# A change to a kernel

A Trainium2 kernel in raw Bass. Each change is traced through the code before it is run; then its result is given, and at the end why.

## The inputs

From the reference program:

~~~python
D_MODEL = 1024
BATCH = 1
SEQ = 512
DEPTH = 1
DEC_BATCH = 1
DEC_SEQ = 1024
PAST_LEN = 128
HEAD_DIM = 64
N_HEADS = D_MODEL // HEAD_DIM
A_HEADS = N_HEADS // 2
A_KV_HEADS = 2
A_GROUP = A_HEADS // A_KV_HEADS
A_RADIUS = 128
B_HEADS = N_HEADS - A_HEADS
B_DILATIONS = ((128, 1), (512, 4), (2048, 16))
A_WIDTH = A_HEADS * HEAD_DIM
A_KV_WIDTH = A_KV_HEADS * HEAD_DIM
B_WIDTH = B_HEADS * HEAD_DIM
MIX_WIDTH = A_WIDTH + B_WIDTH
IN_WIDTH = A_WIDTH + 2 * A_KV_WIDTH + 3 * B_WIDTH
N_EXPERTS = 16
N_GROUPS = 4
EXPERTS_PER_GROUP = N_EXPERTS // N_GROUPS
TOP_K = 2
D_EXPERT = 256
D_SHARED = 256
DEEPNORM_ALPHA = (2 * DEPTH) ** 0.25
DEEPNORM_BETA = (8 * DEPTH) ** -0.25
LN_EPS = 1e-5
RMS_EPS = 1e-6
kernel_name = "hybrid_bidir_window_dilated_moe_encoder"
_drawn_inputs = setup_inputs
def setup_inputs(seed: int = 0) -> dict:
    key = jax.random.key(seed)
    ks = jax.random.split(key, 22)
    nrm = jax.random.normal
    f32 = jnp.float32
    col_scale = jnp.concatenate([
        jnp.ones((A_WIDTH + A_KV_WIDTH,), f32),
        jnp.full((A_KV_WIDTH,), DEEPNORM_BETA, f32),
        jnp.ones((2 * B_WIDTH,), f32),
        jnp.full((B_WIDTH,), DEEPNORM_BETA, f32)])
    return {
        "x_prompt": nrm(ks[0], (BATCH, SEQ, D_MODEL), f32),
        "x_sample": nrm(ks[1], (DEC_BATCH, DEC_SEQ, D_MODEL), f32),
        "w_in": nrm(ks[2], (DEPTH, D_MODEL, IN_WIDTH), f32) * D_MODEL ** -0.5 * col_scale,
        "sink_a": nrm(ks[3], (DEPTH, A_HEADS), f32),
        "norm_a": 1.0 + 0.02 * nrm(ks[4], (DEPTH, A_WIDTH), f32),
        "norm_b": 1.0 + 0.02 * nrm(ks[5], (DEPTH, B_WIDTH), f32),
        "w_out": nrm(ks[6], (DEPTH, MIX_WIDTH, D_MODEL), f32) * MIX_WIDTH ** -0.5 * DEEPNORM_BETA,
        "ln1_g": 1.0 + 0.02 * nrm(ks[7], (DEPTH, D_MODEL), f32),
        "ln1_b": 0.02 * nrm(ks[8], (DEPTH, D_MODEL), f32),
        "w_router": nrm(ks[9], (D_MODEL, N_EXPERTS), f32) * D_MODEL ** -0.5,
        "router_bias": 0.01 * nrm(ks[10], (N_EXPERTS,), f32),
        "w_gate": nrm(ks[11], (DEPTH, N_EXPERTS, D_MODEL, D_EXPERT), f32) * D_MODEL ** -0.5,
        "w_up": nrm(ks[12], (DEPTH, N_EXPERTS, D_MODEL, D_EXPERT), f32) * D_MODEL ** -0.5,
        "w_down": nrm(ks[13], (DEPTH, N_EXPERTS, D_EXPERT, D_MODEL), f32) * D_EXPERT ** -0.5 * DEEPNORM_BETA,
        "ws_gate": nrm(ks[14], (DEPTH, D_MODEL, D_SHARED), f32) * D_MODEL ** -0.5,
        "ws_up": nrm(ks[15], (DEPTH, D_MODEL, D_SHARED), f32) * D_MODEL ** -0.5,
        "ws_down": nrm(ks[16], (DEPTH, D_SHARED, D_MODEL), f32) * D_SHARED ** -0.5 * DEEPNORM_BETA,
        "ln2_g": 1.0 + 0.02 * nrm(ks[17], (DEPTH, D_MODEL), f32),
        "ln2_b": 0.02 * nrm(ks[18], (DEPTH, D_MODEL), f32),
    }
def setup_inputs(seed=0):
    import zlib
    import numpy as np
    out = dict(_drawn_inputs(seed))
    spreads = {}
    factors = {}
    for name, (base, spread) in spreads.items():
        noise = np.random.default_rng([zlib.crc32(name.encode()), seed]).standard_normal(out[name].shape)
        drawn = base * np.exp(spread * noise) if base else spread * noise
        out[name] = __import__('jax').numpy.asarray(drawn.astype(out[name].dtype))
    for name, factor in factors.items():
        out[name] = (out[name] * factor).astype(out[name].dtype)
    return out
~~~

## The kernel

This version passes the check below. Parts that the changes do not touch are left out, as marked.

~~~python
import numpy as np
import concourse.bass as bass
from concourse import mybir
from contextlib import ExitStack
FP32 = mybir.dt.float32
FP32R = mybir.dt.float32r
I32 = mybir.dt.int32
U32 = mybir.dt.uint32
ALU = mybir.AluOpType
ACT = mybir.ActivationFunctionType
AX = mybir.AxisListType
P = 128
D = 1024
KD = D // P
SEQS = ((0, 512), (512, 1024))
TOKENS = 1536
TILES = TOKENS // P
HD = 64
PAIRS = 4
OW = HD + 2
NE = 16
NGRP = 4
DE = 256
ALPHA = 2.0 ** 0.25
LN_EPS = 1e-5
# ... lines 26 to 28 left out
ST = 256
EARLY = 3
LATE = TOKENS // ST - EARLY
SLOT_TILES = (2 * TOKENS + NE * (ST - 1)) // ST // 2 * 2 + 2
MIN_PAIRS = 2 * TOKENS // ST // 2
COLS = SLOT_TILES * 2
# ... lines 35 to 37 left out
GT = 512
# ... lines 39 to 43 left out
OT_UNIT = 55
# ... lines 45 to 52 stand in the diff
    slopes = np.exp2(-8.0 * h / 16).astype(np.float32)
    p = np.arange(P)[:, None]
    hd8 = np.float32(8.0)
    def table(step, ok, slope, mult=None):
        t = -slope * np.abs(step).astype(np.float32)
# ... lines 58 to 68 left out
    tab_2 = np.stack([np.stack([table(4 * rel_2, mult2 > 0, slopes[1::2][2 * i + half], mult2)
                                for half in range(2)], 1) for i in range(PAIRS)])
    row = np.zeros((P, 512), np.float32)
    row[:, 0:128] = np.eye(P)
# ... lines 73 to 80 stand in the diff
                  tab_a, tab_1, tab_2, const, out):
# ... lines 82 to 88 stand in the diff
            return ctx.enter_context(nc.sbuf_tensor(name, list(shape), I32))
        def cut(tensor):
            at = [0]
            def take(*dims):
                n = int(np.prod(dims))
                v = tensor[:, at[0]:at[0] + n]
                at[0] += n
                assert at[0] <= tensor.shape[1], (tensor.name, at[0])
                if len(dims) == 2:
                    v = v.rearrange("p (a b) -> p a b", b=dims[1])
                if len(dims) == 3:
                    v = v.rearrange("p (a b c) -> p a b c", b=dims[1], c=dims[2])
                return v
# ... lines 102 to 112 stand in the diff
        rbias = take(NE)
        nsink = take(8)
# ... lines 115 to 120 stand in the diff
        gcol = take(2)
# ... lines 122 to 131 stand in the diff
        def whole(t, w):
# ... lines 133 to 135 left out
        RAW = 2 * D + KD * D
        with ExitStack() as phase:
# ... lines 138 to 171 left out
            zeros = take(256)
        with ExitStack() as phase:
# ... lines 174 to 179 left out
            with ExitStack() as part:
                part.enter_context(nc.sbuf_tensor("oT0_space", [P, OT0], FP32))
# ... lines 182 to 207 left out
        with ExitStack() as phase:
            phase.enter_context(nc.sbuf_tensor("xg2_space", [P, RAW + 8 * D], FP32))
            xg2 = split_pair(phase, "xgT2", KD * 2 * P)
        d_work = ctx.enter_context(nc.sbuf_tensor("d_work", [P, RAW + TILES * D], FP32))
        take, _ = cut(d_work)
        slab = take(2, D)
# ... lines 214 to 217 left out
        base = take(TILES, D)
        with ExitStack() as phase:
# ... lines 220 to 231 left out
            den = take(TILES)
# ... lines 233 to 236 left out
            cmpj = take(SLOT_TILES, NE)
            ej = take(SLOT_TILES)
# ... lines 239 to 244 stand in the diff
        h_hi, h_lo = split_pair(ctx, "hT", 2 * 512)
# ... lines 246 to 253 stand in the diff
        move(2048)
# ... lines 255 to 259 left out
        zsum, minus_mean, mean_32, zvar, rstd2 = (tri[:, TILES * c:TILES * c + TILES] for c in range(5))
        bank = [ctx.enter_context(nc.psum_tensor(f"bank{b}", [P, 512], FP32)) for b in range(8)]
        names = """id_loaded c_loaded x_ld0 x_ld1 xt_made xts_ready
            v_made v_ready vb_st0 vb_st1 proj_made proj_hi proj_ready dup_done dup_q ta_loaded t1_loaded t2_loaded
            v1_loaded v2_loaded qk_made biased exp_done pT_made pT_ready pv_made o_ready  steps_begun steps_late zeros_ready y_zeroed
            o_st0 o_st1 o_st2 wo_loaded wr_loaded ln1_loaded
            wv_ld0 wv_ld1 wv_ld2 wv_ld3 wv_ld4 wv_ld5 wv_ld6 wv_ld7 wv_hi wv_made xs_hi wraw_ld wq_hi wq_lo wo_hi wo_lo
# ... lines 267 to 277 stand in the diff
        for g in range(3):
            s0, L = SEQS[g > 0]
            for half in range(2):
                hp = slice(HD * half, HD * half + HD)
# ... lines 282 to 289 left out
        for g in range(3):
            s0, L = SEQS[g > 0]
            nb = L // P
            for half in range(2):
                hp = slice(HD * half, HD * half + HD)
                for t in range(4):
# ... lines 296 to 299 left out
                    rows = [(64 if m in (0, nb) else P) for m in (j, j + 1)]
# ... lines 301 to 314 left out
        BLOCKS = [(0, g) for g in range(3)] + [(k, g) for g in range(3) for k in (1, 2)]
# ... lines 316 to 324 left out
        PLAN = proj_plan([(0, 5), (6, 11), (12, 17), (18, 24), (25, 31), (33, 41), (42, 51), (52, 61), (62, 71)])
        PLAN_LAST = proj_plan([(0, 5), (6, 10), (11, 16), (17, 24), (25, 33), (35, 46)])
# ... lines 327 to 329 left out
        def splits(last):
            end = group_end(PLAN_LAST if last else PLAN)
# ... lines 332 to 336 left out
        LATE0 = EARLY + 6
# ... lines 338 to 345 left out
        def _(sp):
# ... lines 347 to 353 left out
            def wait(sem, value):
                sp.wait_ge(S[sem], value)
                if not isinstance(value, int):
                    sp.sem_inc(S["steps_begun"], 1)
# ... lines 358 to 399 left out
            def dup(n, what, g, slot, keys):
                wait("proj_ready", n + 1)
                cols = slice(GT * g, GT * g + GT)
                for half in range(2):
                    rows = slice(HD * half, HD * half + HD)
# ... lines 405 to 448 left out
            def store_o(b, i):
                kind, g = BLOCKS[b]
                wait("o_ready", i * 18 + 2 * b + 2)
                rows = o_d[GT * g:GT * g + GT, bass.ds(i * (2 * OW) + 2 * PAIRS * kind * OW, 2 * OW)]
                rows = rows.rearrange("(s r) e -> s r e", r=4) if kind == 2 else rows.rearrange("(t p) e -> p t e", p=P)
                sp.dma_start(rows, ost[b % 3].rearrange("p t h e -> p t (h e)")).then_inc(o_st[b % 3], 16)
# ... lines 455 to 467 stand in the diff
                else:
                    wait("qk_made", i * UNITS + 1)
                    dup(GROUPS * i + (PRE - 1), "q", 1, 1, None)
                load_v1(i)
                load_v2(i)
# ... lines 473 to 484 stand in the diff
                    sp.wait_ge(S["proj_made"], PRE + GROUPS * i + 3)
# ... lines 486 to 488 left out
                    sp.dma_start(raw_o[:, 4:8, :], w_out[512:1024].rearrange("(k p) n -> p k n", p=P))\
# ... lines 490 to 503 stand in the diff
                    store_o(3, i)
                    dup_pair(4, i)
                    store_o(4, i)
# ... lines 507 to 520 stand in the diff
                store_o(5, i)
# ... lines 522 to 530 left out
                if not last:
                    wait("qk_made", i * UNITS + 56)
                    dup_pair(7, i)
                store_o(7, i)
                if not last:
                    wait("biased", i * UNITS + 72)
# ... lines 537 to 545 left out
            wait("o_ready", 18 * PAIRS)
            sp.wait_ge(S["pT_ready"], UNITS * PAIRS)
            sp.dma_start(xr[:, 0, :], x_t[0]).then_inc(xr_ld[0], 16)
            def load_raw_gu(gate_w, up_w):
                sp.dma_start(raw_gu[:, :, 0:DE], gate_w.rearrange("(k p) f -> p k f", p=P)).then_inc(S["wg_ld"], 16)
                sp.dma_start(raw_gu[:, :, DE:2 * DE], up_w.rearrange("(k p) f -> p k f", p=P))\
                  .then_inc(S["wg_ld"], 16)
            def load_raw_d(w):
                sp.dma_start(raw_d, w.rearrange("(k p) n -> p k n", p=P)).then_inc(S["wd_ld"], 16)
# ... lines 555 to 577 left out
            x1_two = x1_d.rearrange("(q h p) d -> q p h d", h=2, p=P)
            for q in range(EARLY):
                for h in range(2):
                    sp.wait_ge(S[f"x1_st{h}"], 16 * (q + 1))
                if q == 1:
                    sp.wait_ge(S["op_made"], TILES)
# ... lines 584 to 592 stand in the diff
            load_raw_gu(w_gate[first], w_up[first])
            sp.wait_ge(S["table_ready"], 1)
            more = sp.value_load(more_i[0:1, 0:1], min_val=MIN_PAIRS - 2, max_val=SLOT_TILES // 2 - 2)
            def load_d(j):
                e = sp.value_load(ej_i[0:1, bass.ds(j, 1)], min_val=0, max_val=NE - 1)
                sp.wait_ge(S["wd_lo"], j * 4 + 4)
                load_raw_d(w_down[e])
            def load_gu(j):
                e = sp.value_load(ej_i[0:1, bass.ds(j, 1)], min_val=0, max_val=NE - 1)
                sp.wait_ge(S["wg_lo"], j * KD + KD)
                load_raw_gu(w_gate[e], w_up[e])
            with sp.Fori(0, more * 2 + 3) as j:
                load_gu(j + 1)
                load_d(j)
            wait("wg_lo", (more * 2 + 5) * KD)
# ... lines 608 to 615 stand in the diff
            load_late(0)
            load_d(more * 2 + 3)
            load_late(1)
            wait("wd_lo", more * 8 + 20)
            load_raw_d(ws_down)
            for n in range(2, LATE):
                load_late(n)
# ... lines 623 to 628 stand in the diff
                sp.dma_start(out_t[t], ob[:, t % 2, :]).then_inc(out_st[t % 2], 16)
# ... lines 630 to 632 left out
        def _(pe):
# ... lines 634 to 691 left out
            def qk(u, i, last):
                kind, half, q_hi, q_lo, k, n, tab, v = kinds[u]
# ... lines 694 to 702 left out
            def pT(u, i, last):
                kind, half, q_hi, q_lo, k, n, tab, v = kinds[u]
# ... lines 705 to 919 left out
            for t in range(TILES):
                rest = TILES - t
# ... lines 922 to 924 left out
            last.then_inc(S["cum_made"], 1)
            dgu(2, 0, 2)
            ddn(1, 1, 0, 1)
            pe.wait_ge(S["id_need"], 1)
# ... lines 929 to 932 left out
            last.then_inc(S["idm_made"], 1)
# ... lines 934 to 940 left out
            more = pe.value_load(more_i[0:1, 0:1], min_val=MIN_PAIRS - 2, max_val=SLOT_TILES // 2 - 2)
# ... lines 942 to 947 left out
            end = more * 2 + (EARLY + 4 + LATE - 1)
# ... lines 949 to 951 left out
        def _(act):
            def copy(o, i):
                return nc.scalar.activation(o, i, ACT.Copy)
            def two_banks(dst, banks, sem):
# ... lines 956 to 963 stand in the diff
                dst = xT[:, t // 4, 0, :, P * (t % 4):P * (t % 4) + P]
# ... lines 965 to 1028 left out
            def pair(i, last):
                end = group_end(PLAN_LAST if last else PLAN)
# ... lines 1031 to 1060 left out
            def squares(t, s, junk=bank[7][:]):
                act.wait_ge(S["merged"], t + 1)
                for h in range(2):
                    last = nc.scalar.activation(junk, om_of(t, s)[:, 512 * h:512 * h + 512], ACT.Square,
                                                scale=512 ** -0.5, accum_out=ssq[:, s, h:h + 1])
# ... lines 1066 to 1094 left out
            def xg_high(q, half, n, banks=bank[2:4]):
                act.wait_ge(S["xgT_made"], 2 * q + half + 1)
# ... lines 1097 to 1112 left out
            def gu_high(n_k, k, w):
                nc.scalar.activation(w[0][:, bass.ds(k * 512, 512)], raw_gu.rearrange("p k f -> p (k f)")
                                     [:, bass.ds(k * 512, 512)], ACT.Copy).then_inc(S["wg_hi"], 1)
# ... lines 1116 to 1120 left out
            act.wait_ge(S["o_ready"], 18 * PAIRS)
# ... lines 1122 to 1128 stand in the diff
            with act.Fori(0, TILES // 2 - 3) as i:
                for s in range(2):
                    c_step(2 * i + 4 + s, s, lambda d: True)
# ... lines 1132 to 1138 stand in the diff
                    act.wait_ge(S["idm_made"], 1)
                    act.wait_ge(S["table_ready"], 1)
                act.wait_ge(S["gx_made"], q - 1)
                for k in range(KD):
                    gu_high(0, k, w_gu[gu_slot(s, n)])
            def dn_split(q, n):
                if n == 0:
                    act.wait_ge(S["wd_ld"], 16)
                    act.wait_ge(S["res_done"], TILES)
                else:
                    act.wait_ge(S["wd_ld"], (q - (EARLY - 2)) * 16)
                    act.wait_ge(S["dx_made"], 2 * q)
                flat = raw_d.rearrange("p k n -> p (k n)")
                for c in range(4):
                    copy(wd_hi[:, 512 * c:512 * c + 512], flat[:, 512 * c:512 * c + 512]).then_inc(S["wd_hi"], 1)
            def y_rows(q, half):
# ... lines 1155 to 1180 stand in the diff
                    gu_split(q + 1, 1 - s, n + 1)
# ... lines 1182 to 1184 left out
                    x1t(TILES - 1, banks=bank[5:7])
# ... lines 1186 to 1200 stand in the diff
                    xg_high(q + 1, 0, n + 1)
                if n == LATE0:
# ... lines 1203 to 1205 left out
                if n == 0:
                    lg(TILES - 1)
# ... lines 1208 to 1217 stand in the diff
                if not last and not soon and n != EARLY - 1:
# ... lines 1219 to 1225 left out
                elif not last and not soon:
                    xg_high(q + 1, 1, n + 1)
                if EARLY <= n - 1 < LATE0 - 1:
# ... lines 1229 to 1235 stand in the diff
                nc.scalar.activation(minus_mean[:, c], zsum[:, c], ACT.Copy, scale=-1.0 / D)
                nc.scalar.activation(mean_32[:, c], zsum[:, c], ACT.Copy, scale=-1.0 / D / 32)
                act.drain()
                nc.scalar.activation(zjunk, base[:, t, :], ACT.Square, scale=1.0 / 32,
                                     bias=mean_32[:, c], accum_out=zvar[:, c]).then_inc(S["z_var"], 1)
# ... lines 1241 to 1248 left out
            more = act.value_load(more_i[0:1, 0:1], min_val=MIN_PAIRS - 2, max_val=SLOT_TILES // 2 - 2)
            with act.Fori(0, more) as i:
                d_step(2 * i + (EARLY + 3), 0, EARLY + 3)
                d_step(2 * i + (EARLY + 4), 1, EARLY + 4)
# ... lines 1253 to 1265 stand in the diff
            def xt(t):
# ... lines 1267 to 1296 left out
            def bias(u, i, last):
                kind, half, q_hi, q_lo, k, n, tab, v = kinds[u]
# ... lines 1299 to 1304 left out
                V.tensor_tensor_reduce(out=prob[:, u % 2, 0:n], in0=bank[u % 2][:, 0:n], in1=tab,
                                       scale=-(HD ** -0.5), scalar=BIG, op0=ALU.add, op1=ALU.min,
# ... lines 1307 to 1323 left out
            def pair(i, last):
                end = group_end(PLAN_LAST if last else PLAN)
# ... lines 1326 to 1458 left out
            def gu_split(q, s, n):
                flat = raw_gu.rearrange("p k f -> p (k f)")
                w_hi, w_lo = w_gu[gu_slot(s, n)]
                for k in range(KD):
                    w = slice(512 * k, 512 * k + 512)
                    dve.wait_ge(S["wg_hi"], (q - (EARLY - 1)) * KD + (k + 1))
                    V.tensor_tensor(w_lo[:, w], flat[:, w], plain(w_hi[:, w]), ALU.subtract)\
                     .then_inc(S["wg_lo"], 1)
            def dn_split(q, n):
                flat = raw_d.rearrange("p k n -> p (k n)")
                for c in range(4):
                    w = slice(512 * c, 512 * c + 512)
                    dve.wait_ge(S["wd_hi"], c + 1 if n == 0 else (q - (EARLY - 1)) * 4 + (c + 1))
                    V.tensor_tensor(wd_lo[:, w], flat[:, w], plain(wd_hi[:, w]), ALU.subtract)\
# ... lines 1473 to 1484 stand in the diff
                V.tensor_tensor(hx[:, s, :], sg[:, s, :], bank[1][:], ALU.mult).then_inc(S["hx_made"], 1)
            def h_low(q, s):
# ... lines 1487 to 1497 stand in the diff
                if n > LATE0 + 1:
                    add_shared(q - 2, EARLY + n - 2 - LATE0, 1)
                if EARLY <= n - 1 <= LATE0:
# ... lines 1501 to 1514 stand in the diff
                gated(q, s)
                if not last and not soon:
                    xg_low(q + 1, 0, n + 1)
# ... lines 1518 to 1523 stand in the diff
                n = val.shape[1] * val.shape[2] // 4
                v4, c4, r4_ = (a.rearrange("p t e -> p (t e)").rearrange("p (n f) -> p n f", f=4)
                               for a in (val, tmp, rk))
                V.tensor_copy(r4_, start.unsqueeze(1).to_broadcast([P, n, 4]))
# ... lines 1528 to 1548 left out
            def route_groups():
# ... lines 1550 to 1556 left out
                V.scalar_tensor_tensor(flat(msk[:, 0:TILES, :]).rearrange("p (n f) -> p n f", f=4),
                                       flat(grank).unsqueeze(2).to_broadcast([P, TILES * NGRP, 4]), 0.5,
                                       flat(rank).rearrange("p (n f) -> p n f", f=4),
                                       ALU.is_lt, ALU.mult).then_inc(S["cum_need"], 1)
                dve.drain()
                V.tensor_tensor(flat(msc), flat(msk[:, 0:TILES, :]), flat(score), ALU.mult)
                dve.drain()
# ... lines 1564 to 1569 stand in the diff
                V.tensor_copy(slot, bank[2][:, 0:TILES * NE].rearrange("p (t e) -> p t e", e=NE))\
                 .then_inc(S["cum_read"], 1)
                dve.drain()
                V.tensor_scalar(ntil_i[:], ntil_i[:], ST.bit_length() - 1, None, ALU.arith_shift_right)
# ... lines 1574 to 1587 left out
                V.tensor_scalar(ej_i[:], ej, float(NE - 1), None, ALU.min).then_inc(S["ej_ready"], 1)
# ... lines 1589 to 1610 left out
            def route_tables():
# ... lines 1612 to 1619 left out
                for h in range(2):
                    last = V.tensor_tensor(oneB[:, h::2, 0, :], oneB[:, h::2, 0, :],
                                           token_id.unsqueeze(2).to_broadcast([P, TILES, COLS]), ALU.mult)
# ... lines 1623 to 1630 stand in the diff
                    dve.wait_ge(S["ln2_loaded"], 32)
                dve.wait_ge(S["z_rstd"], t + 1)
                if t > 1:
                    dve.wait_ge(out_st[s], t // 2 * 16)
                dve.drain()
                V.scalar_tensor_tensor(zb, base[:, t, :], minus_mean[:, t:t + 1], ln2g, ALU.add, ALU.mult)
                dve.drain()
                V.scalar_tensor_tensor(ob[:, s, :], zb, rstd2[:, t:t + 1], ln2b, ALU.mult, ALU.add)\
                 .then_inc(S["fin_ready"], 1)
# ... lines 1640 to 1670 left out
            more = dve.value_load(more_i[0:1, 0:1], min_val=MIN_PAIRS - 2, max_val=SLOT_TILES // 2 - 2)
# ... lines 1672 to 1674 left out
            d_step(more * 2 + (EARLY + 3), 0, EARLY + 5)
            for n in range(LATE):
# ... lines 1677 to 1690 stand in the diff
            G = nc.gpsimd
            def rsqrt(dst, src, eps):
                G.tensor_tensor(dst, src, eps.to_broadcast([P, dst.shape[1]]), ALU.add)
                pool.drain()
                return G.tensor_tensor(dst, dst, minus_half.to_broadcast([P, dst.shape[1]]), ALU.pow)
            def c_step(t, s, ok, k=None):
# ... lines 1697 to 1699 left out
                if ok(-1):
                    pool.wait_ge(S["ln_var"], t)
                    rsqrt(rstd[:, 1 - s, :], mv[:, 1 - s, 1:2], eps_ln).then_inc(S["ln_rstd"], 1)
                if k is not None:
                    pool.wait_ge(S["wg_hi"], k + 1)
                    w = bass.ds(k * 512, 512)
                    G.tensor_tensor(gu1[1][:, w], raw_gu.rearrange("p k f -> p (k f)")[:, w],
                                    plain(gu1[0][:, w]), ALU.subtract).then_inc(S["wg_lo"], 1)
# ... lines 1708 to 1713 left out
                c_step(t, t % 2, lambda d, t=t: 0 <= t + d < TILES)
# ... lines 1715 to 1724 stand in the diff
                for h in range(2):
                    G.indirect_dma_start(out=xg[:, h, :], out_offset=None, in_=x1_d,
                                         in_offset=bass.IndirectOffsetOnAxis(ap=idc[:, h:h + 1].bitcast(U32),
                                                                             axis=0)).then_inc(S["g_ld"], 16)
# ... lines 1729 to 1780 stand in the diff
def kernel(**inputs):
# ... lines 1782 to 1800 left out
~~~

## The check

Each version is built for the chip and then run in the instruction-level simulator with its race detector on. The run must end, and the outputs must be finite and agree with the reference within bounds. A version can fail by a data race, a semaphore race, a deadlock, NaN or inf, wrong values, a read of memory that it has not written, or a refusal by the build. The simulator fills memory that was never written with NaN and refuses most reads of bytes that still belong to an earlier tile.

## Change 1, to the kernel above

~~~diff
--- before.py
+++ after.py
@@ -45,8 +45,6 @@
 OP_UNIT = 58
 OP_UNITS = 12
 OT0 = 10752
-ZERO_PARTS = 16
-ROWS = 4
 BIG = 3.0e38
 def constants():
     h = np.arange(1, 17, dtype=np.float32)
@@ -73,8 +71,9 @@
     row[:, 128:256] = np.arange(P)[:, None] < np.arange(P)[None, :]
     row[:, 256:384] = np.arange(P)[None, :]
     row[:, 384:384 + COLS] = np.arange(COLS)[None, :]
-    row[:, 440:440 + TILES] = np.arange(TILES)[None, :] * P + np.arange(P)[:, None]
+    row[:, 440:440 + TILES] = np.arange(TILES)[None, :] * P + np.arange(P)[:, None] - TOKENS
     row[:, 452:456] = 3 - np.arange(4)[None, :]
+    row[:, 456] = np.arange(P)
     return {"tab_a": tab_a, "tab_1": tab_1, "tab_2": tab_2, "const": row}
 def encoder_layer(nc, x, w_in, sink, norm_a, norm_b, w_out, ln1_g, ln1_b, w_router, router_bias,
                   w_gate, w_up, w_down, ws_gate, ws_up, ws_down, ln2_g, ln2_b,
@@ -82,7 +81,7 @@
     vb_d = nc.dram_tensor("vb_scratch", (TOKENS, 512), FP32, kind="Internal").ap()
     o_d = nc.dram_tensor("o_scratch", (TOKENS, 3 * PAIRS * 2 * OW), FP32, kind="Internal").ap()
     x1_d = nc.dram_tensor("x1_scratch", (TOKENS, D), FP32, kind="Internal").ap()
-    y_d = nc.dram_tensor("y_scratch", (SLOT_TILES * ST, D), FP32, kind="Internal").ap()
+    acc_d = nc.dram_tensor("acc_scratch", (TOKENS + P, D), FP32, kind="Internal").ap()
     ctx = ExitStack()
     with ctx:
         def isb(name, *shape):
@@ -102,11 +101,11 @@
             def move(word):
                 at[0] = word
             return take, move
-        keep = ctx.enter_context(nc.sbuf_tensor("keep", [P, 1088], FP32))
+        keep = ctx.enter_context(nc.sbuf_tensor("keep", [P, 1089], FP32))
         take, _ = cut(keep)
         cst = take(512)
         ident, tri, iota_p = cst[:, 0:128], cst[:, 128:256], cst[:, 256:384]
-        token_id, rank0 = cst[:, 440:440 + TILES], cst[:, 452:456]
+        token_id, rank0, row_p = cst[:, 440:440 + TILES], cst[:, 452:456], cst[:, 456:457]
         iota_j = cst[:, 384:384 + COLS]
         logits = take(TILES, NE)
         w_rt = take(KD, NE)
@@ -115,6 +114,7 @@
         gains = take(KD)
         minus_half = take(1)
         eps_ln = take(1)
+        eps_z = take(1)
         eps_rms = take(1)
         ones = take(P)
         gtab = take(COLS)
@@ -122,10 +122,12 @@
         two_i = isb("two_i", P, TILES, 2)
         rq_i = isb("rq_i", P, 2, TILES * 2)
         idtab = isb("idtab", P, COLS)
+        dsttab = isb("dsttab", P, COLS)
         ntil_i = isb("ntil_i", P, NE)
         ej_i = isb("ej_i", P, SLOT_TILES)
         more_i = isb("more_i", P, 2)
         idc = isb("idc", P, 2)
+        dstc = isb("dstc", P, 2)
         def split_pair(stack, name, words):
             return [stack.enter_context(nc.sbuf_tensor(name + part, [P, words], FP32R))
                     for part in ("_hi", "_lo")]
@@ -239,6 +241,7 @@
             rq = take(2, TILES * 2)
             oneB = take(2 * TILES, 2, COLS)
             oneA = take(2 * TILES, P)
+            spare = take(COLS)
         gu0 = split_pair(ctx, "w_gu0", GU)
         xg1 = split_pair(ctx, "xgT", KD * 2 * P)
         wd_hi, wd_lo = split_pair(ctx, "w_dn", 2 * D)
@@ -246,8 +249,6 @@
         xg = ctx.enter_context(nc.sbuf_tensor("xg", [P, 2, D], FP32))
         with ExitStack() as phase:
             xg3 = split_pair(phase, "xgT3", KD * 2 * P)
-            rbuf_t = phase.enter_context(nc.sbuf_tensor("rbuf", [P, ROWS * D], FP32))
-            rbuf = rbuf_t[:].rearrange("p (b d) -> p b d", d=D)
         gu1 = split_pair(ctx, "w_gu1", GU)
         w_gu = (gu0, gu1)
         take, move = cut(d_work)
@@ -267,11 +268,11 @@
             od_ld0 od_ld1 xr_ld0 xr_ld1 x1_st0 x1_st1 op_made res_done oT_made oT_hi oT_lo om_ready
             merge_need merge_exp merged squares rms_rstd ln_var ln_rstd x1_ready x1T_made x1T_ready
             lg_made lg_ready lgexp_done
-            rows_ld rows1_ld base_set wg_ld wd_ld wg_hi wg_lo wd_hi wd_lo xgT_made xg_hi xg_lo gx_made sg_ready
+            rows_ld rows1_ld base_ld acc_st acc_copied wg_ld wd_ld wg_hi wg_lo wd_hi wd_lo xgT_made xg_hi xg_lo gx_made sg_ready
             hx_made h_hi h_lo dx_made y_read0 y_read1 y_st0 y_st1
-            cum_need cum_made cum_read ej_ready id_need idm_made table_ready ids_col gathers_begun g_ld late_ld
-            gcol_ready ln2_loaded z_added z_var z_eps z_rstd fin_ready out_st0 out_st1""".split()
-        names += [f"e_add{t}" for t in range(TILES)] + [f"r_ld{b}" for b in range(ROWS)]
+            cum_need cum_made cum_read ej_ready id_need idm_made table_ready ids_col dst_col gathers_begun stores_begun g_ld late_ld
+            gcol_ready ln2_loaded z_var z_eps z_rstd fin_ready out_st0 out_st1""".split()
+        names += [f"acc_ld{t}" for t in range(TILES)]
         S = {n: ctx.enter_context(nc.semaphore(n)) for n in names}
         block = ctx.enter_context(nc.Block())
         kinds = []
@@ -455,13 +456,9 @@
             def dup_pair(n, i):
                 what, g, slot = PROJ[n]
                 dup(PRE + GROUPS * i + n, what, g, slot, KB)
-            def zero_y(n):
-                rest = (SLOT_TILES * ST - 2 * TOKENS) // ZERO_PARTS
-                sp.dma_start(y_d[bass.ds(n * rest + 2 * TOKENS, rest), :]
-                             .rearrange("(p a) (h d) -> p (a h) d", p=P, d=256),
-                             zeros.unsqueeze(1).to_broadcast([P, 4 * rest // P, 256]))\
-                  .then_inc(S["y_zeroed"], 16)
             sp.wait_ge(S["zeros_ready"], 1)
+            sp.dma_start(acc_d[TOKENS:TOKENS + P, :].rearrange("p (h d) -> p h d", d=256),
+                         zeros.unsqueeze(1).to_broadcast([P, 4, 256])).then_inc(S["y_zeroed"], 16)
             def pair(i, last):
                 if i == 0:
                     dup(PRE - 1, "k", 0, None, KB)
@@ -473,12 +470,10 @@
                 wait("qk_made", i * UNITS + 8)
                 dup_pair(0, i)
                 store_o(0, i)
-                zero_y(i * 4 + 0)
                 if not last:
                     load_kb(i + 1, 3 * i + 4)
                 dup_pair(1, i)
                 store_o(1, i)
-                zero_y(i * 4 + 1)
                 wait("qk_made", i * UNITS + 16)
                 dup_pair(2, i)
                 if last:
@@ -490,14 +485,10 @@
                       .then_inc(S["wo_loaded"], 16)
                 store_o(2, i)
                 if not last:
-                    zero_y(i * 4 + 2)
-                if not last:
                     wait("biased", i * UNITS + 24)
                     sp.dma_start(tA, tab_a[i + 1]).then_inc(S["ta_loaded"], 16)
                 dup_pair(3, i)
-                if last:
-                    zero_y(i * 4 + 2)
-                else:
+                if not last:
                     load_qa(i + 1, 3 * i + 5)
                 wait("qk_made", i * UNITS + 24)
                 if last:
@@ -507,14 +498,12 @@
                     sp.wait_ge(o_st[0], 16 * 11 + 16)
                     sp.wait_ge(o_st[1], 16 * 11 + 16)
                     sp.dma_start(odt[0], od_t[0]).then_inc(od_ld[0], 16)
-                    zero_y(i * 4 + 3)
                     dup_pair(5, i)
                     sp.dma_start(ln1g, ln1_g.partition_broadcast(P)).then_inc(S["ln1_loaded"], 16)
                     sp.dma_start(ln1b, ln1_b.partition_broadcast(P)).then_inc(S["ln1_loaded"], 16)
                 else:
                     dup_pair(4, i)
                     store_o(3, i)
-                    zero_y(i * 4 + 3)
                     wait("qk_made", i * UNITS + 40)
                     dup_pair(5, i)
                     store_o(4, i)
@@ -584,9 +573,15 @@
                     sp.dma_start(xg[:], x1_two[q]).then_inc(S["rows1_ld"], 16)
                     continue
                 if q > 1:
-                    sp.wait_ge(S["base_set"], 2)
                     sp.wait_ge(S["xgT_made"], 2)
                 sp.dma_start(slab, x1_two[q]).then_inc(S["rows_ld"], 16)
+            for q in range(EARLY):
+                sp.dma_start(base[:, 2 * q:2 * q + 2, :], x1_two[q]).then_inc(S["base_ld"], 16)
+            for h in range(2):
+                sp.wait_ge(S[f"x1_st{h}"], 16 * (TILES // 2))
+            late = slice(EARLY * ST, TOKENS)
+            sp.dma_start(acc_d[late].rearrange("(p a) d -> p (a d)", p=P),
+                         x1_d[late].rearrange("(p a) d -> p (a d)", p=P)).then_inc(S["acc_copied"], 16)
             sp.wait_ge(S["ej_ready"], 1)
             sp.wait_ge(S["wg_lo"], KD)
             first = sp.value_load(ej_i[0:1, 0:1], min_val=0, max_val=NE - 1)
@@ -608,8 +603,6 @@
             load_raw_gu(ws_gate, ws_up)
             def load_late(n):
                 wait("xgT_made", (more * 2 + (EARLY + 4 + n)) * 2)
-                if n > 0:
-                    sp.wait_ge(S["base_set"], 2 * (EARLY + n))
                 for h in range(2):
                     sp.dma_start(xg[:, h, :], x1_d[ST * (EARLY + n) + P * h:ST * (EARLY + n) + P * h + P, :])\
                       .then_inc(S["late_ld"], 16)
@@ -623,6 +616,11 @@
             wait("wg_lo", (more * 2 + 6) * KD)
             sp.dma_start(ln2g, ln2_g.partition_broadcast(P)).then_inc(S["ln2_loaded"], 16)
             sp.dma_start(ln2b, ln2_b.partition_broadcast(P)).then_inc(S["ln2_loaded"], 16)
+            for half in range(2):
+                wait("y_st0" if half == 0 else "y_st1", more * 32 + 64)
+            acc_t = acc_d.rearrange("(t p) d -> t p d", p=P)
+            for t in (0, 1, 6, 7, 2, 3, 8, 9, 4, 5, 10, 11):
+                sp.dma_start(base[:, t, :], acc_t[t]).then_inc(S[f"acc_ld{t}"], 16)
             out_st = (S["out_st0"], S["out_st1"])
             for t in range(TILES):
                 sp.wait_ge(S["fin_ready"], t + 1)
@@ -956,8 +954,7 @@
                 copy(dst[:, 0:4, :], banks[0][:].rearrange("p (k c) -> p k c", c=P))
                 copy(dst[:, 4:8, :], banks[1][:].rearrange("p (k c) -> p k c", c=P)).then_inc(sem, 1)
             vb_st = (S["vb_st0"], S["vb_st1"])
-            for n, c in (("vb_st0", 16), ("vb_st1", 16), ("o_st0", 16), ("o_st1", 16), ("o_st2", 16),
-                         ("y_st0", 16), ("y_st1", 16)):
+            for n, c in (("vb_st0", 16), ("vb_st1", 16), ("o_st0", 16), ("o_st1", 16), ("o_st2", 16)):
                 act.sem_inc(S[n], c)
             def xt(t):
                 act.wait_ge(S["xt_made"], t + 1)
@@ -1122,7 +1119,7 @@
             for t in range(2):
                 c_step(t, t % 2, lambda d, t=t: 0 <= t + d < TILES, t)
             act.wait_ge(S["wg_ld"], 32)
-            act.wait_ge(S["y_zeroed"], 16 * ZERO_PARTS)
+            act.wait_ge(S["y_zeroed"], 16)
             for t in range(2, 4):
                 c_step(t, t % 2, lambda d, t=t: 0 <= t + d < TILES)
                 gu_high(0, t - 2, gu1)
@@ -1132,7 +1129,6 @@
                     gu_high(0, 2 * i + 2 + s, gu1)
             for t in range(TILES - 2, TILES):
                 c_step(t, t % 2, lambda d, t=t: 0 <= t + d < TILES, t)
-            y_t = y_d.rearrange("(t p) d -> t p d", p=P)
             def gu_split(q, s, n):
                 act.wait_ge(S["wg_ld"], (q - (EARLY - 2)) * 32)
                 if n == EARLY:
@@ -1155,26 +1151,23 @@
                 act.wait_ge(S["dx_made"], 2 * q + half + 1)
                 if half == 0:
                     act.wait_ge(S["gcol_ready"], q - (EARLY - 1))
-                act.wait_ge(S["y_st0" if half == 0 else "y_st1"], (q - (EARLY - 1)) * 16)
+                if not (isinstance(q, int) and q == EARLY):
+                    act.wait_ge(S["y_st0" if half == 0 else "y_st1"], (q - EARLY) * 16)
                 for c in range(2):
                     last = nc.scalar.activation(slab[:, half, 512 * c:512 * c + 512], bank[4 + 2 * half + c][:],
                                                 ACT.Copy, scale=gcol[:, half:half + 1])
                 last.then_inc(S["y_read0" if half == 0 else "y_read1"], 1)
-                act.wait_ge(S["y_read0" if half == 0 else "y_read1"], q + 1)
-                act.dma_start(y_t[2 * q + (half - 2 * EARLY)], slab[:, half, :])\
-                   .then_inc(S["y_st0" if half == 0 else "y_st1"], 16)
-            def base_set(tile, rows):
-                for h in range(2):
-                    nc.scalar.activation(base[:, 2 * tile + h, :], rows[:, h, :], ACT.Copy, scale=ALPHA)\
-                      .then_inc(S["base_set"], 1)
+            acc_two = acc_d[0:TOKENS].rearrange("(q h p) d -> q p h d", h=2, p=P)
+            def store_early():
+                for tile in range(EARLY):
+                    for half in range(2):
+                        act.wait_ge(S["y_read0" if half == 0 else "y_read1"], tile + 1)
+                    act.dma_start(acc_two[tile], base[:, 2 * tile:2 * tile + 2, :]).then_inc(S["acc_st"], 16)
             def d_step(q, s, n):
                 last = n == LATE0 + LATE - 1
                 soon = n in (0, EARLY, LATE0)
                 if EARLY <= n - 2 < LATE0 - 1:
                     y_rows(q - 2, 1)
-                if n == LATE0:
-                    act.wait_ge(S["late_ld"], 32)
-                    base_set(EARLY, xg)
                 if EARLY <= n - 1 <= LATE0:
                     dn_split(q - 1, n - 1)
                 if EARLY < n + 1 <= LATE0:
@@ -1186,15 +1179,6 @@
                 if n == 1:
                     for h in range(2):
                         act.wait_ge(S[f"x1_st{h}"], 16 * (TILES // 2))
-                if n == 1:
-                    act.wait_ge(S["rows1_ld"], 16)
-                    base_set(n, xg)
-                elif n < EARLY:
-                    act.wait_ge(S["rows_ld"], 16 * (n // 2 + 1))
-                    base_set(n, slab)
-                if n > LATE0:
-                    act.wait_ge(S["late_ld"], 32 * (n - LATE0 + 1))
-                    base_set(EARLY + n - LATE0, xg)
                 if n == LATE0:
                     y_rows(q - 1, 0)
                 if soon:
@@ -1208,10 +1192,15 @@
                     act.wait_ge(S["lg_ready"], TILES)
                     nc.scalar.activation(score.rearrange("p t e -> p (t e)"), logits.rearrange("p t e -> p (t e)"),
                                          ACT.Exp, scale=-1.0).then_inc(S["lgexp_done"], 1)
-                if last:
-                    act.wait_ge(S["wg_lo"], (q - (EARLY - 2)) * KD - (LATE - 1) * KD)
+                if n == EARLY:
+                    store_early()
+                if n == LATE0 + 1:
+                    act.wait_ge(S["wg_lo"], (q - (EARLY - 2)) * KD - KD)
                     act.sem_inc(S["steps_late"], 1)
                     for t in range(2):
+                        z_stats(t)
+                if last:
+                    for t in range(2, 5):
                         z_stats(t)
                 act.wait_ge(S["gx_made"], q + 1)
                 nc.scalar.activation(sg[:, s, :], bank[0][:], ACT.Silu).then_inc(S["sg_ready"], 1)
@@ -1229,7 +1218,9 @@
                     y_rows(q - 1, 0)
             def z_stats(t):
                 c = slice(t, t + 1)
-                act.wait_ge(S["z_added"], t + 1)
+                act.wait_ge(S[f"acc_ld{t}"], 16)
+                if t >= 2 * EARLY:
+                    act.wait_ge(S["y_read0" if t % 2 == 0 else "y_read1"], more * 2 + (EARLY + 5 + t // 2 - EARLY))
                 act.drain()
                 nc.scalar.activation(zjunk, base[:, t, :], ACT.Copy, accum_out=zsum[:, c])
                 act.drain()
@@ -1253,13 +1244,14 @@
             d_step(more * 2 + (EARLY + 3), 0, EARLY + 5)
             for n in range(LATE):
                 d_step(more * 2 + (EARLY + 4 + n), (n + 1) % 2, LATE0 + n)
-            for t in range(2, TILES):
+            for t in range(5, TILES):
                 z_stats(t)
         @block.vector
         def _(dve):
             V = nc.vector
             V.memset(ones, 1.0)
             V.memset(eps_ln, LN_EPS)
+            V.memset(eps_z, LN_EPS / ALPHA ** 2)
             V.memset(eps_rms, RMS_EPS)
             V.memset(minus_half, -0.5)
             V.memset(zeros, 0.0).then_inc(S["zeros_ready"], 1)
@@ -1473,12 +1465,13 @@
                      .then_inc(S["wd_lo"], 1)
             def add_shared(q, tile, half):
                 dve.wait_ge(S["dx_made"], 2 * q + half + 1)
-                dve.wait_ge(S["base_set"], 2 * tile + half + 1)
                 if tile >= EARLY:
-                    dve.wait_ge(S[f"e_add{2 * tile + half}"], 16)
+                    dve.wait_ge(S[f"acc_ld{2 * tile + half}"], 16)
+                else:
+                    dve.wait_ge(S["base_ld"], 16 * EARLY)
                 for c in range(2):
                     b = base[:, 2 * tile + half, 512 * c:512 * c + 512]
-                    last = V.tensor_tensor(b, b, bank[4 + 2 * half + c][:], ALU.add)
+                    last = V.scalar_tensor_tensor(b, bank[4 + 2 * half + c][:], 1.0 / ALPHA, b, ALU.mult, ALU.add)
                 last.then_inc(S["y_read0" if half == 0 else "y_read1"], 1)
             def gated(q, s):
                 dve.wait_ge(S["sg_ready"], q + 1)
@@ -1487,11 +1480,6 @@
                 dve.wait_ge(S["h_hi"], q + 1)
                 V.tensor_tensor(h_lo[:, s * 512:s * 512 + 512], hx[:, s, :],
                                 plain(h_hi[:, s * 512:s * 512 + 512]), ALU.subtract).then_inc(S["h_lo"], 1)
-            def add_rows(t):
-                dve.wait_ge(S[f"r_ld{t % ROWS}"], 16 * (t // ROWS) + 16)
-                dve.wait_ge(S[f"e_add{t}"], 16)
-                dve.drain()
-                V.tensor_tensor(base[:, t, :], base[:, t, :], rbuf[:, t % ROWS, :], ALU.add).then_inc(S["z_added"], 1)
             def d_step(q, s, n):
                 last = n == LATE0 + LATE - 1
                 soon = n in (0, EARLY, LATE0)
@@ -1501,14 +1489,9 @@
                     dn_split(q - 1, n - 1)
                 if EARLY < n + 1 <= LATE0:
                     gu_split(q + 1, 1 - s, n + 1)
-                if n == LATE0 + 1:
-                    add_rows(0)
-                    add_rows(1)
                 if last:
-                    add_rows(2)
-                    z_out(0, 0)
-                    add_rows(3)
-                    z_out(1, 1)
+                    for t in range(1, 5):
+                        z_out(t, t % 2)
                 if soon:
                     xg_low(q + 1, 0, n + 1)
                     xg_low(q + 1, 1, n + 1)
@@ -1518,6 +1501,8 @@
                 h_low(q, s)
                 if not last and not soon:
                     xg_low(q + 1, 1, n + 1)
+                if n == LATE0 + 1:
+                    z_out(0, 0)
                 if n > LATE0:
                     add_shared(q - 1, EARLY + n - 1 - LATE0, 0)
             def ranks(val, tmp, rk, start):
@@ -1564,6 +1549,8 @@
                 V.tensor_reduce(den, msc, AX.X, ALU.add)
                 dve.drain()
                 V.reciprocal(den, den)
+                dve.drain()
+                V.tensor_scalar(den, den, 1.0 / ALPHA, None, ALU.mult)
             def route_slots():
                 dve.wait_ge(S["cum_made"], 1)
                 V.tensor_scalar(ntil_i[:], bank[2][:, TILES * NE:(TILES + 1) * NE], float(ST - 1), None, ALU.add)
@@ -1623,8 +1610,13 @@
                 last.then_inc(S["id_need"], 1)
             def route_done():
                 dve.wait_ge(S["idm_made"], 1)
+                ids = bank[2][:, 0:COLS]
                 V.tensor_copy(gtab, bank[2][:, COLS:2 * COLS])
-                V.tensor_copy(idtab[:], bank[2][:, 0:COLS]).then_inc(S["table_ready"], 1)
+                V.tensor_scalar(spare, ids, 0.0, row_p, ALU.is_equal, ALU.mult)
+                V.tensor_scalar(idtab[:], ids, float(TOKENS), float(TOKENS - 1), ALU.add, ALU.min)
+                dve.drain()
+                V.scalar_tensor_tensor(dsttab[:], ids, float(TOKENS), spare, ALU.add, ALU.add)\
+                 .then_inc(S["table_ready"], 1)
             out_st = (S["out_st0"], S["out_st1"])
             def z_out(t, s):
                 if t == 0:
@@ -1677,14 +1669,11 @@
                 d_step(more * 2 + (EARLY + 4 + n), (n + 1) % 2, LATE0 + n)
             end = more * 2 + (EARLY + 4 + LATE - 1)
             add_shared(end - 1, EARLY + LATE - 2, 1)
-            for t in range(2, 4):
-                add_rows(t + 2)
+            for t in range(5, 7):
                 z_out(t, t % 2)
             for half in range(2):
                 add_shared(end, EARLY + LATE - 1, half)
-            for t in range(4, TILES):
-                if t + 2 < TILES:
-                    add_rows(t + 2)
+            for t in range(7, TILES):
                 z_out(t, t % 2)
         @block.gpsimd
         def _(pool):
@@ -1715,10 +1704,8 @@
             pool.wait_ge(S["table_ready"], 1)
             for h in range(2):
                 pool.wait_ge(S[f"x1_st{h}"], 16 * (TILES // 2))
-            def gather(q, s):
+            def gather(q):
                 pool.wait_ge(S["xgT_made"], q * 2)
-                if s == 0:
-                    pool.wait_ge(S["base_set"], 4)
                 G.tensor_copy(idc[:], idtab[:, bass.ds((q - EARLY) * 2, 2)]).then_inc(S["ids_col"], 1)
                 pool.wait_ge(S["ids_col"], q - (EARLY - 1))
                 pool.sem_inc(S["gathers_begun"], 1)
@@ -1729,52 +1716,47 @@
             def weights(q):
                 pool.wait_ge(S["y_read1"], q)
                 G.tensor_copy(gcol, gtab[:, bass.ds((q - EARLY) * 2, 2)]).then_inc(S["gcol_ready"], 1)
-            gather(EARLY, 0)
-            gather(EARLY + 1, None)
+            def add_to_tokens(q):
+                if not isinstance(q, int):
+                    pool.wait_ge(S["y_st0"], (q - EARLY) * 16)
+                    pool.wait_ge(S["y_st1"], (q - EARLY) * 16)
+                else:
+                    pool.wait_ge(S["y_zeroed"], 16)
+                    pool.wait_ge(S["acc_copied"], 16)
+                    pool.wait_ge(S["acc_st"], 16 * EARLY)
+                G.tensor_copy(dstc[:], dsttab[:, bass.ds((q - EARLY) * 2, 2)]).then_inc(S["dst_col"], 1)
+                pool.wait_ge(S["dst_col"], q - (EARLY - 1))
+                for half in range(2):
+                    pool.wait_ge(S["y_read0" if half == 0 else "y_read1"], q + 1)
+                    pool.sem_inc(S["stores_begun"], 1)
+                    G.indirect_dma_start(out=acc_d,
+                                         out_offset=bass.IndirectOffsetOnAxis(ap=dstc[:, half:half + 1].bitcast(U32),
+                                                                              axis=0),
+                                         in_=slab[:, half, :], in_offset=None, compute_op=ALU.add)\
+                     .then_inc(S["y_st0" if half == 0 else "y_st1"], 16)
+            gather(EARLY)
+            gather(EARLY + 1)
+            weights(EARLY)
+            gather(EARLY + 2)
+            gather(EARLY + 3)
+            add_to_tokens(EARLY)
+            weights(EARLY + 1)
             more = pool.value_load(more_i[0:1, 0:1], min_val=MIN_PAIRS - 2, max_val=SLOT_TILES // 2 - 2)
-            with pool.Fori(0, more * 2 + 2) as i:
-                weights(i + EARLY)
-                gather(i + (EARLY + 2), None)
+            with pool.Fori(0, more * 2) as i:
+                gather(i + (EARLY + 4))
+                add_to_tokens(i + (EARLY + 1))
+                weights(i + (EARLY + 2))
             end = more * 2 + (EARLY + 3)
+            add_to_tokens(end - 2)
             weights(end - 1)
+            add_to_tokens(end - 1)
             weights(end)
-            for half in range(2):
-                pool.wait_ge(S["y_st0" if half == 0 else "y_st1"], more * 32 + 80)
-                pool.sem_inc(S["gathers_begun"], 1)
-            def first_rows(t):
-                if t >= 2 * EARLY:
-                    pool.wait_ge(S["base_set"], t + 1)
-                G.indirect_dma_start(out=base[:, t, :], out_offset=None, in_=y_d,
-                                     in_offset=bass.IndirectOffsetOnAxis(ap=two_i[:, t, 0:1].bitcast(U32), axis=0),
-                                     compute_op=ALU.add).then_inc(S[f"e_add{t}"], 16)
-            def second_rows(t):
-                if t >= ROWS:
-                    pool.wait_ge(S["z_added"], t - ROWS + 1)
-                G.indirect_dma_start(out=rbuf[:, t % ROWS, :], out_offset=None, in_=y_d,
-                                     in_offset=bass.IndirectOffsetOnAxis(ap=two_i[:, t, 1:2].bitcast(U32), axis=0))\
-                 .then_inc(S[f"r_ld{t % ROWS}"], 16)
-            def z_rsqrt(t, s):
+            add_to_tokens(end)
+            for t in range(TILES):
                 pool.wait_ge(S["z_var"], t + 1)
-                G.tensor_tensor(rstd2[:, t:t + 1], zvar[:, t:t + 1], eps_ln, ALU.add).then_inc(S["z_eps"], 1)
+                G.tensor_tensor(rstd2[:, t:t + 1], zvar[:, t:t + 1], eps_z, ALU.add).then_inc(S["z_eps"], 1)
                 pool.wait_ge(S["z_eps"], t + 1)
                 G.tensor_tensor(rstd2[:, t:t + 1], rstd2[:, t:t + 1], minus_half, ALU.pow).then_inc(S["z_rstd"], 1)
-            for t in (6, 7):
-                first_rows(t)
-            for t in range(3):
-                first_rows(t)
-                second_rows(t)
-            for t in (8, 9):
-                first_rows(t)
-            for t in range(3, 2 * EARLY):
-                first_rows(t)
-                second_rows(t)
-                z_rsqrt(t - 3, t % 2)
-            for t in (10, 11):
-                first_rows(t)
-            for t in range(2 * EARLY, TILES + 3):
-                if t < TILES:
-                    second_rows(t)
-                z_rsqrt(t - 3, t % 2)
 _WEIGHTS = ["w_in", "sink_a", "norm_a", "norm_b", "w_out", "ln1_g", "ln1_b", "w_router", "router_bias",
             "w_gate", "w_up", "w_down", "ws_gate", "ws_up", "ws_down", "ln2_g", "ln2_b"]
 _WHOLE = {"w_router", "router_bias"}
~~~

### Trace

1. The diff in order.
- Constants: `ZERO_PARTS` and `ROWS` go. Token ids are shifted by `-TOKENS`, and column 456 holds the partition number.
- DRAM: `y_d` becomes `acc_d` of 1536 + 128 rows.
- SBUF: `keep` 1089, `eps_z`, `row_p`, `dsttab`, `dstc` and `spare` come in; `rbuf` goes.
- Semaphores: `base_set`, `z_added`, `e_add*`, `r_ld*` go; `base_ld`, `acc_st`, `acc_copied`, `dst_col`, `stores_begun`, `acc_ld*` come.
- SP: one zero store, `base` loads, late `x1` copy, `acc_ld` loads, fewer `base_set` waits.
- ACT: no `y_st` seed, `store_early`, `z_stats` moved earlier.
- DVE: scaled `add_shared`, `den` scaled, new `route_done`, `z_out` moved.
- Pool: `add_to_tokens` scatter-adds; the gather/weights order changes.

2. Constants and space. COLS is 56, since SLOT_TILES = 7152 // 256 = 27, then 26 + 2 = 28. Columns 384..439, 440..451, 452..455 and 456 do not overlap. `keep` grows by one word and `eps_z = take(1)` takes it. `dsttab` and `dstc` are under 256 bytes. `spare` needs 56 words in a routing buffer whose size is left out, so its `assert` cannot be tested.

3. Scale. Does dropping ALPHA keep the result? The old sum is α·x1 + shared + experts. The new one is x1 + shared/α (`1.0 / ALPHA, b, ALU.mult, ALU.add`) + experts/α (`V.tensor_scalar(den, den, 1.0 / ALPHA`). Layer norm cancels the factor when epsilon becomes `LN_EPS / ALPHA ** 2`, which `eps_z` is. The added drain separates the in-place `den` operations. This closes.

4. Routing table. A filled slot gives `ids` in -1536..-1; an empty one gives 0. `spare` is the partition number only when `ids` is 0. `dsttab` is therefore the token, or 1536 + p for padding. `idtab` is min(ids + 1536, 1535), in bounds. Each instruction has one PSUM tensor, and a drain precedes the read of `spare`. Within one column all 128 destinations differ: tokens of one expert are distinct and padding rows differ by p.

5. Pool order. Tiles run from 3 to `end` = 2·more + 6. Before the loop: gathers 3, 4, weights 3, gathers 5, 6, add 3, weights 4. Trip i does gather i+7, add i+4, weights i+5. At i = 0 these are 7, 4, 5; at i = 2 they are 9, 6, 7; at i = 2·more-1 they are `end`, `end`-3, `end`-2. The tail adds `end`-2, `end`-1, `end`, with weights `end`-1 and `end`. None is missing or doubled.

6. Can that order hang? Gather 6 needs `xgT_made` 12, that is tile 5 transposed, around step 4. ACT then needs `gcol_ready` 1 for `y_rows(3, 0)`, and weights 3 has run. `y_rows(4, 0)` needs `gcol_ready` 2 and `y_st0` 16, both from instructions after gather 6 that need only `y_rows(3, ...)`. The printed waits form no cycle.

7. `slab` reuse. The seed of `y_st0`/`y_st1` is gone, so the first `y_rows` skips its wait and tile 4 waits for 16. The last total is 16·(2·more + 4) = 32·more + 64, exactly SP's value. This closes.

8. `base` early. Loads bump `base_ld` to 48, and `add_shared` waits for all 48. `store_early` waits for `y_read` 1, 2, 3, and Pool's first add waits for `acc_st` 48, `acc_copied` and `y_zeroed`. So `acc_d` is initialised before accumulation. Which earlier buffers lie under `base`, and where DVE performs the early `add_shared` calls relative to ACT's `store_early`, are left out.

9. Tail. `acc_ld` follows all `y_st`, so each early `base` tile is overwritten only after its store. For t = 6 `z_stats` waits for 2·more + 8, which is 3 early + 2·more + 4 routed + 1 late. For t = 10 it is 2·more + 10, the third late tile. DVE does `add_shared` of tile 4 before `z_out(5)` and `z_out(6)`, and of tile 5 before `z_out(7)`. ACT's `z_stats(2..4)` need only `acc_ld`. Pool's reciprocal roots for all 12 tiles match. `wg_lo` at LATE0 + 1 evaluates to (2·more + 6)·KD, the value it had. This closes on the printed lines.

10. Is an accumulate ordered against other accesses of the same rows? Across tiles yes: dynamic `add_to_tokens(q)` waits for both `y_st` of the previous tile before issuing, which covers a token's two experts. Within one tile the loop is:
`pool.wait_ge(S["y_read0" if half == 0 else "y_read1"], q + 1)`
`G.indirect_dma_start(out=acc_d, ...compute_op=ALU.add)`.
Half 1 waits for `y_read1`, an ACT copy into `slab`. It does not wait for half 0's `y_st0`. ACT's own `y_rows(q, 1)` waits for `y_st1` of the previous tile, not for `y_st0` of this one. Half 0 can still be in flight.

11. Do the two halves share rows? Filled slots do not: both columns belong to one expert. Padding does. `dsttab` for padding is 1536 + p with no term for the half, and `acc_d` has only P such rows. A tile with 100 filled slots pads partitions 100..127 in half 0 and all 128 in half 1, so rows 1636..1663 are read, added and written by both. Any tile with fewer than 128 tokens does this. With 3072 choices over 16 experts (mean 192) and 256-slot tiles, an expert under 128, an expert a little over 256, or an empty tile from rounding to pairs makes such a tile likely. A detector taking the whole indirect target as touched would see the overlap in every tile.

12. Does the shared Pool queue order them? The Trainium skill's DMA page says two DMAs through one engine or queue are not ordered, and that an accumulating DMA beside another access of its bytes must wait for the earlier one's semaphore. No such wait exists here. The values are harmless, as padding gates are 0 and rows 1536 onward are never loaded by `acc_ld`. Wrong output is therefore not expected; unordered DRAM access is what remains.

13. Weighing. Scale, counts, initial contents and queue order close. The unseen `base` neighbours and early DVE order stay open but show no fault. The concrete fault is the pair of accumulating scatters of one tile onto the same padding rows of `acc_d`, first met at the first lightly filled tile. The forecast is a DRAM data race. The doubt is whether the detector follows indirect accumulates on one queue this strictly.

Verdict before the run: it fails with a data race (chance of passing: 45 in 100).

### Result

The version passed the check. It also gave the right result on a Trainium2 chip.

## Why change 1 passed

A near version failed with a data race:

~~~text
RaceCondition: Single-core race (core 0)
WRITE(dstc) without proper synchronization with prior op READ(dstc) that updates y_st0 to 16, but this WRITE only waited on y_st0 >= 0.
Prior Instruction I-12105 :  PL DMACopy out=[dt.float32@acc_scratch_set:[[1024, 1664], [1, 1024]]] in=[dt.float32@d_work_set:[[22528, 128], [1, 1024]], dt.uint32@dstc_set:[[2, 128], [1, 1]], R[Pool_last_index_12103]] queue=qPoolDynamic mode=Copy oob_is_err=True cce_op=AluOpType.add single_packet=False ant_dge_precooked=False  update:S[y_st0]+=16
Current Instruction I-12151 :  PL TensorCopy out=[dt.int32@dstc_set:[[2, 128], [1, 2]]] in=[dt.int32@dsttab_set:R[Pool_tmp_12158][[56, 128], [1, 2]]]  update:S[dst_col]++1
~~~

From that version to this one:

~~~diff
--- before.py
+++ after.py
@@ -1718,6 +1718,4 @@
                 G.tensor_copy(gcol, gtab[:, bass.ds((q - EARLY) * 2, 2)]).then_inc(S["gcol_ready"], 1)
             def add_to_tokens(q):
-                G.tensor_copy(dstc[:], dsttab[:, bass.ds((q - EARLY) * 2, 2)]).then_inc(S["dst_col"], 1)
-                pool.wait_ge(S["dst_col"], q - (EARLY - 1))
                 if not isinstance(q, int):
                     pool.wait_ge(S["y_st0"], (q - EARLY) * 16)
@@ -1727,4 +1725,6 @@
                     pool.wait_ge(S["acc_copied"], 16)
                     pool.wait_ge(S["acc_st"], 16 * EARLY)
+                G.tensor_copy(dstc[:], dsttab[:, bass.ds((q - EARLY) * 2, 2)]).then_inc(S["dst_col"], 1)
+                pool.wait_ge(S["dst_col"], q - (EARLY - 1))
                 for half in range(2):
                     pool.wait_ge(S["y_read0" if half == 0 else "y_read1"], q + 1)
~~~

The fragile place is the single offset buffer `dstc`. Both scatter-adds of a tile read it as DMA offsets, and `G.tensor_copy(dstc[:], ...)` rewrites it for the next tile. The passing code first runs `pool.wait_ge(S["y_st0"], (q - EARLY) * 16)` and the same wait on `y_st1`. For q = 4 both ask for 16, so both scatters of tile 3 have completed. `dst_col` then orders the copy before the new scatters.

The near version put the copy above those waits. Its message shows that: prior I-12105 reads `dstc` and raises `y_st0` to 16, while I-12151 writes `dstc` having waited only for `y_st0 >= 0`. The pair is likely half 0 of tile 3 and the copy of tile 4. The deciding rule is in the message: a write needs proper synchronization with the earlier reader, here a wait for `y_st0` to reach 16.

The same two waits keep a token's two expert additions apart, since they fall in different tiles. Within a tile, filled rows are distinct. Padding rows 1536 to 1663 can be hit by both halves, but no `acc_ld` load reads them. The DMA page says an overlapping accumulate may lose an addition; here only such unread rows could suffer. The checker raised nothing, and no run shows why.

The trace in hindsight. Step 13's forecast went wrong; what steps 10 to 12 say of the code holds, but step 11's "likely" is a guess about how the tokens fall, and nothing printed shows such a tile in this run. Step 12's "what remains" is "unordered DRAM access", and step 13 turns that into a reported race, which needs such a tile to be run. The padding overlap of step 11 can still occur in the passing version; step 12 itself showed it harmless to the values, because `acc_t[t]` is loaded only for tiles 0 to 11. The DMA page's warning concerns lost additions, and those would fall only in unread rows.

No step asked who still reads `dstc` when the next tile's copy writes it. Step 10 found the two `y_st` waits but used them only for rows of `acc_d`. The printed order, waits, then `G.tensor_copy(dstc[:], ...)`, then `dst_col`, closes that reuse. Step 6 is also incomplete where it says "need only": the first `add_to_tokens` waits for `y_zeroed`, `acc_copied` and `acc_st` as well, as step 8 partly uses; the run ended, so these waits close no cycle. The recounted numbers hold: 28 slot tiles, 56 columns, final `y_st` 32·more + 64, thresholds 2·more + 8 and 2·more + 10.

To carry over. When an indirect DMA takes its offsets from one reused SBUF buffer, check that the copy refilling it comes after waits on the completion of every DMA that read the old offsets. When accumulating scatters overlap, check separately whether anything ever reads the rows they share.
